# A change to a kernel

A Trainium2 kernel in raw Bass. Each change is traced through the code before it is run; then its result is given, and at the end why.

## The inputs

From the reference program:

~~~python
D_MODEL = 1024
BATCH = 1
SEQ = 2048
DEPTH = 1
D_MIX = D_MODEL
A_WIDTH = D_MIX // 2
A_GROUPS = 4
A_CH = A_WIDTH // A_GROUPS
CHUNK = 128
SB_WIDTH = D_MIX - A_WIDTH
SB_HEADS = 8
SB_HEAD_DIM = SB_WIDTH // SB_HEADS
QBLK = 128
IN_WIDTH = 2 * A_WIDTH + 3 * SB_WIDTH
MEM_LEN = 256
X_HEADS = 4
X_HEAD_DIM = D_MODEL // X_HEADS
N_GROUPS = 4
EXPERTS_PER_GROUP = 8
N_EXPERTS = N_GROUPS * EXPERTS_PER_GROUP
TOP_K = 2
D_EXPERT = D_MODEL // 2
MOE_BLOCK = 128
EPS = 1e-6
kernel_name = "hybrid_gmlp_stickbreak_hiermoe_trunk"
_drawn_inputs = setup_inputs
def setup_inputs(seed: int = 0) -> dict:
    key = jax.random.key(seed)
    ks = jax.random.split(key, 32)
    f32 = jnp.float32
    n = lambda k, shape, s: jax.random.normal(k, shape, f32) * s
    gain = lambda k, shape: 1.0 + 0.05 * jax.random.normal(k, shape, f32)
    L, D = DEPTH, D_MODEL
    return {
        "x": jax.random.normal(ks[0], (BATCH, SEQ, D), f32),
        "mem": jax.random.normal(ks[1], (BATCH, MEM_LEN, D), f32),
        "norm_mix": gain(ks[2], (L, D)),
        "w_in": n(ks[3], (L, D, IN_WIDTH), D ** -0.5),
        "v_norm": gain(ks[4], (L, A_GROUPS, A_CH)),
        "w_spatial": n(ks[5], (L, A_GROUPS, CHUNK, CHUNK), CHUNK ** -0.5),
        "b_spatial": gain(ks[6], (L, A_GROUPS, CHUNK)),
        "out_norm_a": gain(ks[7], (L, A_WIDTH)),
        "out_norm_b": gain(ks[8], (L, SB_WIDTH)),
        "w_out": n(ks[9], (L, D_MIX, D), D_MIX ** -0.5),
        "norm_cross": gain(ks[10], (L, D)),
        "norm_mem": gain(ks[11], (L, D)),
        "w_xq": n(ks[12], (L, D, D), D ** -0.5),
        "w_xk": n(ks[13], (L, D, D), D ** -0.5),
        "w_xv": n(ks[14], (L, D, D), D ** -0.5),
        "w_xo": n(ks[15], (L, D, D), D ** -0.5),
        "norm_moe": gain(ks[16], (L, D)),
        "w_group": n(ks[17], (L, D, N_GROUPS), D ** -0.5),
        "b_group": n(ks[18], (L, N_GROUPS), 0.01),
        "w_router": n(ks[19], (L, D, N_EXPERTS), D ** -0.5),
        "b_router": n(ks[20], (L, N_EXPERTS), 0.01),
        "w1": n(ks[21], (L, N_EXPERTS, D, D_EXPERT), D ** -0.5),
        "w3": n(ks[22], (L, N_EXPERTS, D, D_EXPERT), D ** -0.5),
        "w2": n(ks[23], (L, N_EXPERTS, D_EXPERT, D), D_EXPERT ** -0.5),
        "norm_final": gain(ks[24], (D,)),
    }
def setup_inputs(seed=0):
    import zlib
    import numpy as np
    out = dict(_drawn_inputs(seed))
    spreads = {}
    factors = {'norm_cross': 5.245,
     'norm_mem': 4.79,
     'b_group': 33.108,
     'b_router': 33.081,
     'norm_moe': 5.006}
    for name, (base, spread) in spreads.items():
        noise = np.random.default_rng([zlib.crc32(name.encode()), seed]).standard_normal(out[name].shape)
        drawn = base * np.exp(spread * noise) if base else spread * noise
        out[name] = __import__('jax').numpy.asarray(drawn.astype(out[name].dtype))
    for name, factor in factors.items():
        out[name] = (out[name] * factor).astype(out[name].dtype)
    return out
~~~

## The kernel

This version passes the check below. Parts that the changes do not touch are left out, as marked.

~~~python
import numpy as np
import concourse.bass as bass
from concourse import mybir
from concourse.alu_op_type import AluOpType as ALU
from contextlib import ExitStack
ACT = mybir.ActivationFunctionType
AX = mybir.AxisListType
F32 = mybir.dt.float32
F32R = mybir.dt.float32r
BF16 = mybir.dt.bfloat16
I32 = mybir.dt.int32
U32 = mybir.dt.uint32
P = 128
BANK = 512
EPS = 1e-6
class Scope:
# ... lines 17 to 25 left out
    def two_views(self, name, shape):
        at = self.next_at()
        cut = self.sbuf(name, shape, F32R)
# ... lines 29 to 35 left out
    def sem(self, name):
        self.sems.append(self.nc.alloc_semaphore(f"{self.stage}_{name}"))
        return self.sems[-1]
def as_f32(tile):
    return tile.bitcast(F32)
# ... lines 41 to 44 left out
def wait_past(engine, sem, count):
    if not isinstance(count, int) or count > 0:
        engine.wait_ge(sem, count)
def project(nc, x, gain, w_in, v_gain, w_spatial, b_spatial, out_gain, ident, half, ident_bf, above, first_heads, qt, kt, v, ya, parked):
    tokens, width = x.shape
    tiles, rows = tokens // P, width // P
    groups, chan = v_gain.shape
    per = BANK // P
# ... lines 53 to 60 stand in the diff
        if a + 2 < per:
            order.append(("turn", a + 2))
    for quad in range(quads):
        products = [(c, quad, f) for c in ((Q, K, V) if quad == quads - 1 else (Q, K) if quad == 0 else (V, Q, K)) for f in range(per)]
        turns = [("turn", per * (quad + 1) + a) for a in range(per)] if quad < quads - 1 else []
# ... lines 66 to 74 left out
    n_units = len(units)
    Z_SLOTS, X_SLOTS, OUT_SLOTS = 4, 3, 3
    with ExitStack() as stack:
# ... lines 78 to 84 left out
        h_hi = s.sbuf("h_hi", [P, 2, rows, BANK], F32R)
        h_lo = s.sbuf("h_lo", [P, 2, rows, BANK], F32R)
        at = s.next_at()
        xs = s.sbuf("xs", [P, X_SLOTS, width])
# ... lines 89 to 92 left out
        u_act = s.over("u_act", [P, 2, BANK], F32, at + 16 * BANK)
        at = s.next_at()
        gains = s.sbuf("gains", [P, width])
        v_act = s.over("v_act", [P, BANK], F32, at)
# ... lines 97 to 109 left out
        z_ps = s.psum("z_ps", [P, Z_SLOTS, BANK])
# ... lines 111 to 117 left out
        squared, meaned, rooted, h_done, ht_done, hh_done, hl_done = (
            s.sem(n) for n in ("squared", "meaned", "rooted", "h_done", "ht_done", "hh_done", "hl_done"))
        z_done, qk_hi, qk_lo, v_copied = (s.sem(n) for n in ("z_done", "qk_hi", "qk_lo", "v_copied"))
        consts_loaded, spatial_loaded, spatial_masked, spatial_t, spatial_ready = (
            s.sem(n) for n in ("consts_loaded", "spatial_loaded", "spatial_masked", "spatial_t", "spatial_ready"))
        u_done, v_done, v_squared, v_meaned, v_rooted, v_scaled, v_ready = (
            s.sem(n) for n in ("u_done", "v_done", "v_squared", "v_meaned", "v_rooted", "v_scaled", "v_ready"))
        mixed, gate_done, y_squared, y_meaned, y_rooted, y_done = (
# ... lines 126 to 134 left out
        with nc.Block() as block:
            @block.sync
            def _(sp):
                def load_x(t):
                    sp.dma_start(xs[:, t % X_SLOTS], x[t * P:(t + 1) * P, :]).then_inc(x_loaded[t % X_SLOTS], 16)
                def load_w(c):
                    for r in range(rows):
                        sp.dma_start(w_raw[slot_of[c]][:, r], w_in[r * P:(r + 1) * P, c * BANK:(c + 1) * BANK]
                                     ).then_inc(w_loaded[slot_of[c]][r], 16)
# ... lines 144 to 154 left out
                def park(quad):
                    sp.wait_ge(hl_done, per * (quad + 1))
                    for part, h in enumerate((h_hi, h_lo)):
                        sp.dma_start(parked[quad, part], as_f32(h[:, quad % 2].rearrange("p r t -> p (r t)"))).then_inc(parked_out[quad % 2], 16)
                def fetch(quad):
                    for part, h in enumerate((h_hi, h_lo)):
                        sp.dma_start(as_f32(h[:, quad % 2].rearrange("p r t -> p (r t)")), parked[quad, part]).then_inc(parked_in[quad % 2], 16)
# ... lines 162 to 167 left out
                for step in order:
                    if step[0] == "turn":
                        t = step[1]
                        if t + X_SLOTS < tiles:
                            sp.wait_ge(ht_done, t + 1)
                            load_x(t + X_SLOTS)
                        continue
# ... lines 175 to 184 stand in the diff
                        sp.dma_start(v_gains[:], v_gain.rearrange("g c -> (g c)").partition_broadcast(P)).then_inc(consts_loaded, 16)
                        sp.dma_start(out_gains[:], out_gain.partition_broadcast(P)).then_inc(consts_loaded, 16)
# ... lines 187 to 197 left out
                for m in range(tiles):
                    if m == per:
                        sp.wait_ge(z_done, n_units + 2 * per)
# ... lines 201 to 244 left out
            def _(act):
# ... lines 246 to 249 left out
                def high_h(t):
# ... lines 251 to 255 left out
                    for part in range(2):
                        cut = slice(part * rows // 2, (part + 1) * rows // 2)
                        last = nc.scalar.copy(h_hi[:, quad % 2, cut, in_quad(t)], ht_ps[:, cut])
                    last.then_inc(hh_done, 1)
                def cut_w(c, these):
                    i = slot_of[c]
                    for r in these:
                        act.wait_ge(w_loaded[i][r], 32 if c in (U, G) else 16)
                        nc.scalar.copy(w_hi[i][:, r], w_raw[i][:, r]).then_inc(w_hi_done, 1)
                def take(n):
# ... lines 266 to 271 left out
                    else:
                        done = heads_before[n]
                        wait_past(act, qk_stored[done % OUT_SLOTS], 16 * (done // OUT_SLOTS))
                        nc.scalar.activation(qk_out[:, done % OUT_SLOTS, 0], z_ps[:, n % Z_SLOTS], ACT.Copy,
                                             scale=head_dim ** -0.5 if c == Q else 1.0).then_inc(qk_hi, 1)
# ... lines 277 to 279 left out
                for step in order:
                    if step[0] == "turn":
# ... lines 282 to 288 left out
                        if t == 2:
                            cut_w(Q, range(rows))
                        if t == 3:
                            cut_w(K, range(rows))
# ... lines 293 to 301 stand in the diff
                    nc.scalar.activation(junk[:, m % 2, 0:BANK], gated[:], ACT.Square, accum_out=y_stat[:, 0:1]).then_inc(y_squared, 1)
# ... lines 303 to 315 stand in the diff
                def norm(t):
# ... lines 317 to 319 left out
                    nc.vector.scalar_tensor_tensor(out=xs[:, t % X_SLOTS], in0=xs[:, t % X_SLOTS], scalar=stat[:, t, 2:3], in1=gains[:],
                                                   op0=ALU.mult, op1=ALU.mult).then_inc(h_done, 1)
                def low_h(t):
                    dve.wait_ge(hh_done, t + 1)
                    for part in range(2):
                        cut = slice(part * rows // 2, (part + 1) * rows // 2)
                        last = nc.vector.tensor_tensor(h_lo[:, t // per % 2, cut, in_quad(t)], ht_ps[:, cut],
                                                       as_f32(h_hi[:, t // per % 2, cut, in_quad(t)]), ALU.subtract)
                    last.then_inc(hl_done, 1)
                def cut_w(c, these):
                    i = slot_of[c]
                    for r in these:
                        dve.wait_ge(w_hi_done, cut_order.index(c) * rows + r + 1)
                        nc.vector.tensor_tensor(w_lo[i][:, r], w_raw[i][:, r], as_f32(w_hi[i][:, r]), ALU.subtract).then_inc(w_lo_done, 1)
                def take(n):
# ... lines 335 to 340 left out
                    nc.vector.scalar_tensor_tensor(out=low, in0=z_ps[:, n % Z_SLOTS], scalar=head_dim ** -0.5 if c == Q else 1.0, in1=high,
                                                   op0=ALU.mult, op1=ALU.subtract).then_inc(qk_lo, 1)
# ... lines 343 to 345 left out
                for step in order:
                    if step[0] == "turn":
# ... lines 348 to 354 left out
                        if t == 2:
                            cut_w(Q, range(rows))
                        if t == 3:
                            cut_w(K, range(rows))
# ... lines 359 to 367 stand in the diff
                    for g in range(groups):
                        last = nc.vector.scalar_tensor_tensor(
                            out=gated[:, g * P:(g + 1) * P], in0=mix_ps[:, g], scalar=bias[:, g:g + 1],
                            in1=u_act[:, m % 2, g * P:(g + 1) * P], op0=ALU.add, op1=ALU.mult)
                    last.then_inc(gate_done, 1)
# ... lines 373 to 384 left out
                for m in range(tiles):
                    if m:
                        dve.wait_ge(u_done, m)
                        gate(m - 1)
                    dve.wait_ge(v_done, m + 1)
                    nc.vector.tensor_tensor(v_sq[:], v_act[:], v_act[:], ALU.mult).then_inc(v_squared, 1)
# ... lines 391 to 395 left out
                    nc.vector.tensor_tensor(by_group(v_sq[:]), by_group(v_act[:]), per_group(v_stat[:, 2]), ALU.mult).then_inc(v_scaled, 1)
                    dve.wait_ge(v_scaled, m + 1)
                    wait_past(dve, mixed, m)
                    nc.vector.tensor_tensor(v_norm[:], v_sq[:], v_gains[:], ALU.mult).then_inc(v_ready, 1)
                    if m:
                        norm_y(m - 1)
                gate(tiles - 1)
                norm_y(tiles - 1)
            @block.tensor
            def _(pe):
                def turn(t):
                    pe.wait_ge(h_done, t + 1)
                    wait_past(pe, hl_done, t)
                    for r in range(rows):
                        last = nc.tensor.transpose(ht_ps[:, r], xs[:, t % X_SLOTS, r * P:(r + 1) * P], ident)
                    last.then_inc(ht_done, 1)
                def bank_free(n):
                    if n < Z_SLOTS:
# ... lines 414 to 420 stand in the diff
                        pe.wait_ge(qk_lo, heads_before[past] + 1)
                def by_features(n):
                    c, quad, f = units[n]
                    i, cols = slot_of[c], slice(f * P, (f + 1) * P)
                    pe.wait_ge(hl_done, per * (quad + 1))
                    bank_free(n)
                    for r in range(rows):
                        if quad == 0 and f == 0:
                            pe.wait_ge(w_lo_done, cut_order.index(c) * rows + r + 1)
                        last = split_product(nc.tensor, z_ps[:, n % Z_SLOTS], w_hi[i][:, r, cols], w_lo[i][:, r, cols],
                                             h_hi[:, quad % 2, r], h_lo[:, quad % 2, r], r == 0, r == rows - 1)
                    last.then_inc(z_done, 1)
                def by_tokens(n, t, c, first):
                    i, quad = slot_of[c], t // per
                    bank_free(n)
                    for r in range(rows):
                        if first:
                            pe.wait_ge(w_lo_done, cut_order.index(c) * rows + r + 1)
                        last = split_product(nc.tensor, z_ps[:, n % Z_SLOTS], h_hi[:, quad % 2, r, in_quad(t)], h_lo[:, quad % 2, r, in_quad(t)],
                                             w_hi[i][:, r], w_lo[i][:, r], r == 0, r == rows - 1)
                    last.then_inc(z_done, 1)
                def mix(m):
                    pe.wait_ge(v_ready, m + 1)
                    wait_past(pe, gate_done, m)
# ... lines 445 to 448 left out
                for step in order:
                    if step[0] == "turn":
                        turn(step[1])
                    elif step[0] == V:
                        t = per * step[1] + step[2]
                        pe.wait_ge(hl_done, t + 1)
                        by_tokens(number[step], t, V, t == 0)
                    else:
                        by_features(number[step])
                for m, t in enumerate(gate_tiles):
# ... lines 459 to 475 stand in the diff
        self.head_dim, self.tokens, self.per, self.chunks = head_dim, tokens, BANK // P, tokens // BANK
# ... lines 477 to 507 left out
def attend_stick(nc, qt, kt, v, loads, out_loads, ident, ident_bf, above, yb_t):
    pairs, head_dim, tokens = qt.shape[0], qt.shape[2] // 2, qt.shape[3]
    tiles = tokens // P
# ... lines 511 to 519 left out
    n_units = len(units)
# ... lines 521 to 524 left out
    SLOTS, W_SLOTS, T_SLOTS, LEFTS = 4, 8, 6, 4
    SCAN_AT, WEIGHT_AT, T_AT, AV_AT, OUT_AT = 1, 2, 4, 6, 7
    with ExitStack() as stack:
# ... lines 528 to 534 left out
        z_ps = s.psum("z_ps", [P, SLOTS, BANK])
# ... lines 536 to 538 left out
        z_done, leave_done, take_done, scanned, weight_done = (
            s.sem(n) for n in ("z_done", "leave_done", "take_done", "scanned", "weight_done"))
# ... lines 541 to 546 left out
        with nc.Block() as block:
# ... lines 548 to 585 left out
            def _(pe):
# ... lines 587 to 609 left out
                def gather_values(n):
# ... lines 611 to 618 left out
                    for b in range(blocks):
                        for side in range(2):
                            cut = slice(side * head_dim, (side + 1) * head_dim)
# ... lines 622 to 663 left out
            def _(dve):
# ... lines 665 to 677 left out
                def copy_turned(n):
                    dve.wait_ge(t_done, n + 1)
                    if n >= T_SLOTS:
                        dve.wait_ge(av_done, past(n - T_SLOTS))
                    blocks = units[n][4] // P
                    nc.vector.tensor_copy(weight_t[:, n % T_SLOTS, 0:blocks], t_ps[:, n % 2, 0:blocks]).then_inc(copied_dve, 1)
                for n in range(n_units + T_AT):
                    if 0 <= n - SCAN_AT < n_units:
# ... lines 686 to 692 stand in the diff
        s = Scope(nc, stack, "mem")
# ... lines 694 to 698 left out
        z_ps = s.psum("z_ps", [P, 4, BANK])
        rest_loaded, wv_loaded = s.sem("rest_loaded"), [s.sem(f"wv_loaded{i}") for i in range(2)]
        t_done, t_act, t_dve, z_done, z_act, z_dve = (s.sem(n) for n in ("t_done", "t_act", "t_dve", "z_done", "z_act", "z_dve"))
        products = [("k", n) for n in range(rows // 2)] + [("v", n) for n in range(rows // 2)]
        def target(kind, n):
            return (key_t if kind == "k" else value_t)[:, 2 * n:2 * n + 2].rearrange("p r m -> p (r m)")
        with nc.Block() as block:
            @block.sync
            def _(sp):
                sp.dma_start(wk_rest[:], w_k[early * P:, :].rearrange("(r p) c -> p r c", p=P)).then_inc(rest_loaded, 16)
                for i in range(2):
# ... lines 710 to 715 stand in the diff
            @block.scalar
            def _(act):
                act.wait_ge(t_done, 1)
                nc.scalar.copy(m_t[:, :, 0:P], t_ps[:, 0]).then_inc(t_act, 1)
                for n, (kind, at) in enumerate(products):
                    if n % 2 == 0:
                        act.wait_ge(z_done, n + 1)
                        nc.scalar.copy(target(kind, at), z_ps[:, n % 4]).then_inc(z_act, 1)
            @block.vector
            def _(dve):
                dve.wait_ge(t_done, 2)
                nc.vector.tensor_copy(m_t[:, :, P:2 * P], t_ps[:, 1]).then_inc(t_dve, 1)
                for n, (kind, at) in enumerate(products):
                    if n % 2 == 1:
                        dve.wait_ge(z_done, n + 1)
                        nc.vector.tensor_copy(target(kind, at), z_ps[:, n % 4]).then_inc(z_dve, 1)
# ... lines 732 to 755 left out
class OutLoads:
    SLOTS = 3
    def __init__(self, s, ya, yb_gain, w_out, x):
        self.ya, self.gain, self.w_out, self.x = ya, yb_gain, w_out, x
        self.rows, self.width = w_out.shape[0] // P, w_out.shape[1]
# ... lines 761 to 763 left out
        self.xs = s.sbuf("out_xs", [P, self.SLOTS, self.width])
# ... lines 765 to 780 left out
class MemLoads:
    EARLY = 5
    def __init__(self, s, nc, mem, gain, w_k):
        self.mem, self.gain, self.w_k = mem, gain, w_k
        self.slots, self.width = mem.shape
        self.tiles, self.rows = self.slots // P, self.width // P
# ... lines 787 to 789 left out
        self.gains = s.over("mem_gains", [P, self.width], F32, self.at + self.tiles * size)
# ... lines 791 to 796 stand in the diff
        sp.dma_start(self.gains[:], self.gain.partition_broadcast(P)).then_inc(self.loaded, 16)
        sp.dma_start(self.wk[:], self.w_k[0:self.EARLY * P, :].rearrange("(r p) c -> p r c", p=P)).then_inc(self.wk_loaded, 16)
# ... lines 799 to 813 left out
def project_out(nc, loads, yb_t, memory, ident, half, x1):
    tokens, width = x1.shape
    tiles, rows, pairs = tokens // P, width // P, yb_t.shape[1]
# ... lines 817 to 819 left out
    with ExitStack() as stack:
# ... lines 821 to 829 left out
        z_ps = s.psum("z_ps", [P, 4, BANK])
        t_ps = s.psum("t_ps", [P, 2, rows - pairs, P])
        sum_ps = s.psum("sum_ps", [P, tiles])
        assert nc.sbuf_base <= memory.at
        w_lo, w_raw, ys, xs = loads.w_lo, loads.w_raw, loads.ys, loads.xs
        ones_set, w_hi_done, w_lo_done = s.sem("ones_set"), s.sem("w_hi_done"), s.sem("w_lo_done")
# ... lines 836 to 842 stand in the diff
        def of_b(t):
            return yb_t[:, :, t * P:(t + 1) * P]
        with nc.Block() as block:
            @block.sync
            def _(sp):
                for t in range(tiles):
                    if t == 1:
                        memory.load_first(sp)
                    if t + loads.SLOTS < tiles:
                        sp.wait_ge(t_done, t + 1)
                        loads.load_y(sp, t + loads.SLOTS)
                    sp.wait_ge(added, 4 * t + 4)
                    sp.dma_start(x1[t * P:(t + 1) * P, :], xs[:, t % loads.SLOTS]).then_inc(stored[t % loads.SLOTS], 16)
# ... lines 856 to 863 stand in the diff
                for t in range(tiles):
                    pool.wait_ge(meaned, t + 1)
                    nc.gpsimd.tensor_tensor(stat[:, t, 1:2], stat[:, t, 0:1], half[:, 0:1], ALU.pow).then_inc(rooted, 1)
                    if t == MEMORY_AT:
                        memory.root(nc, pool, half)
            @block.scalar
            def _(act):
                def high_b(t):
                    wait_past(act, z_done, 4 * (t - 1))
                    nc.scalar.copy(y_hi[:, t % 2, from_b], of_b(t)).then_inc(b_hi, 1)
# ... lines 874 to 876 left out
                def high_a(t):
                    act.wait_ge(t_done, t + 1)
                    nc.scalar.copy(y_hi[:, t % 2, from_a], t_ps[:, t % 2]).then_inc(a_hi, 1)
                def cut_w(these):
                    for r, bank in these:
                        act.wait_ge(loads.w_loaded[r], 16)
                        if r >= rows - pairs:
                            act.wait_ge(loads.gains_loaded, 16)
                            cut = nc.scalar.activation(w_hi[:, r, banks[bank]], w_raw[:, r, banks[bank]], ACT.Copy,
                                                       scale=loads.gains[:, r - rows + pairs:r - rows + pairs + 1])
                        else:
                            cut = nc.scalar.copy(w_hi[:, r, banks[bank]], w_raw[:, r, banks[bank]])
                        cut.then_inc(w_hi_done, 1)
# ... lines 890 to 903 left out
            def _(dve):
# ... lines 905 to 917 left out
                def cut_w(these, nth):
                    for n, (r, bank) in enumerate(these):
                        dve.wait_ge(w_hi_done, nth + n + 1)
                        raw, high, low = (w[:, r, banks[bank]] for w in (w_raw, w_hi, w_lo))
                        if r >= rows - pairs:
                            cut = nc.vector.scalar_tensor_tensor(out=low, in0=raw, scalar=loads.gains[:, r - rows + pairs:r - rows + pairs + 1],
                                                                 in1=as_f32(high), op0=ALU.mult, op1=ALU.subtract)
                        else:
                            cut = nc.vector.tensor_tensor(low, raw, as_f32(high), ALU.subtract)
                        cut.then_inc(w_lo_done, 1)
# ... lines 928 to 1008 left out
        self.xs = s.sbuf("cross_xs", [P, 2, w_q.shape[1]])
# ... lines 1010 to 1022 left out
def attend_memory(nc, x1, gain_q, ahead, key_t, value_t, gain_moe, w_group, w_router, b_group, b_router,
                  ident, half, x2, hm, logits):
    tokens, width = x1.shape
    tiles, rows = tokens // P, width // P
# ... lines 1027 to 1031 left out
    with ExitStack() as stack:
# ... lines 1033 to 1039 left out
        xs, work = ahead.xs, ahead.work
        h_hi, h_lo = s.sbuf("h_hi", [P, rows, P], F32R), s.sbuf("h_lo", [P, rows, P], F32R)
        p_parts = s.sbuf("p_parts", [P, 2, rows, P], F32R)
        wq_t = s.sbuf("wq_t", [P, 2, rows, P])
        p_sb, x2_sb, hm_sb = work[:, 0], work[:, 1], work[:, 2]
# ... lines 1045 to 1050 left out
        h_ps = s.psum("h_ps", [P, rows, P])
        s_ps = s.psum("s_ps", [P, rows, P])
        z_ps = s.psum("z_ps", [P, width])
# ... lines 1054 to 1064 left out
        halves = [slice(0, rows // 2), slice(rows // 2, rows)]
        banks = [slice(0, BANK), slice(BANK, 2 * BANK)]
        def rounds(engine, step):
            for b in range(-2, 3):
                step(b, b % 2)
            with engine.Fori(0, (tiles - 8) // 2) as j:
                step(2 * j + 3, 1)
# ... lines 1072 to 1077 stand in the diff
            @block.sync
            def _(sp):
                def load_x(t, slot):
                    sp.dma_start(xs[:, slot], x1[bass.ds(t * P, P), :]).then_inc(x_loaded[slot], 16)
# ... lines 1082 to 1130 left out
            def _(act):
                nc.scalar.preload_act_table(ACT.Exp)
                def copy_wt(n):
                    act.wait_ge(wt_done, n + 1)
                    wait_past(act, sk_done, n - 1)
                    nc.scalar.copy(wq_t[:, n % 2, halves[0]], h_ps[:, halves[0]]).then_inc(wt_act, 1)
                def square(t, slot, nth):
                    act.wait_ge(x_loaded[slot], 16 * nth)
# ... lines 1139 to 1144 stand in the diff
                    if n + 1 < rows:
                        copy_wt(n + 1)
                    act.wait_ge(sk_done, n + 1)
# ... lines 1148 to 1153 stand in the diff
                    last.then_inc(vo_cut, 1)
                    if n == rows - 2:
                        square(0, 0, 1)
                def step(b, slot):
                    if there(b, 0):
# ... lines 1159 to 1163 left out
                    if there(b, -1):
                        act.wait_ge(added, b)
                        act.wait_ge(squared, b + 2 if there(b, 2) else tiles)
                        wait_past(act, hm_done, b - 1)
                        nc.scalar.activation(junk[:], x2_sb, ACT.Square, accum_out=m_stat[:, 0:1]).then_inc(m_squared, 1)
                    if there(b, 3):
                        square(b + 3, 1 - slot, (b + 3) // 2 + 1)
                    if there(b, -1):
                        act.wait_ge(tm_done, b)
                        wait_past(act, logit_done, b - 1)
# ... lines 1174 to 1185 stand in the diff
                        for h in range(heads):
                            cut = slice(h * slots, (h + 1) * slots)
                            last = nc.scalar.activation(p_sb[:, cut], z_ps[:, cut], ACT.Exp,
# ... lines 1189 to 1192 left out
            def _(dve):
                def norm(t, slot):
# ... lines 1195 to 1197 left out
                    nc.vector.tensor_scalar(xs[:, slot], xs[:, slot], stat[:, 2:3], None, ALU.mult).then_inc(h_done, 1)
                def copy_wt(n):
# ... lines 1200 to 1205 stand in the diff
                    if n + 1 < rows:
                        copy_wt(n + 1)
                    dve.wait_ge(sk_cut, n + 1)
                    for bank in banks:
# ... lines 1210 to 1215 stand in the diff
                    last.then_inc(vo_ready, 1)
                    if n == rows - 2:
                        norm(0, 0)
                dve.wait_ge(consts_loaded, 80)
                def step(b, slot):
                    if there(b, -1):
# ... lines 1222 to 1226 left out
                    if there(b, 0):
# ... lines 1228 to 1230 left out
                        last.then_inc(pl_done, 1)
                    if there(b, -1):
# ... lines 1233 to 1235 left out
                        wait_past(dve, tm_done, b - 1)
                        wait_past(dve, hm_stored, 16 * (b - 1))
                        nc.vector.scalar_tensor_tensor(out=hm_sb, in0=x2_sb, scalar=m_stat[:, 2:3], in1=m_gains[:],
                                                       op0=ALU.mult, op1=ALU.mult).then_inc(hm_done, 1)
                    if there(b, 3):
                        norm(b + 3, 1 - slot)
                    if there(b, 1):
                        dve.wait_ge(scored, b + 2)
# ... lines 1244 to 1254 stand in the diff
                        dve.wait_ge(inverted, b + 2)
                        weights = p_sb.rearrange("p (h m) -> p h m", h=heads)
                        nc.vector.tensor_tensor(weights, weights, soft_stat[:, 3].unsqueeze(2).broadcast_to([P, heads, slots]),
                                                ALU.mult).then_inc(p_done, 1)
                    if there(b, -1):
# ... lines 1260 to 1264 left out
            def _(pe):
                def transposes(out, of, done):
                    for r in range(rows):
                        last = nc.tensor.transpose(out[:, r], of[:, r * P:(r + 1) * P], ident)
                    last.then_inc(done, 1)
                def turn_wq(n):
                    pe.wait_ge(wq_loaded[n % 2], 16 * (n // 2 + 1))
# ... lines 1272 to 1277 stand in the diff
                        turn_wq(n + 1)
                    pe.wait_ge(wt_act, n + 1)
                    pe.wait_ge(wt_dve, n + 1)
                    wait_past(pe, sk_ready, n)
                    for h in range(heads):
                        for r in range(per_head):
# ... lines 1284 to 1289 stand in the diff
                    for bank in banks:
                        for r in range(per_head):
                            last = nc.tensor.matmul(x_ps[:, bank], value_t[:, per_head * h + r, at:at + P],
# ... lines 1293 to 1298 stand in the diff
                        if isinstance(b, int) and b == -1:
                            pe.wait_ge(sk_ready, rows)
                        wait_past(pe, exped, b + 1)
                        for bank in banks:
                            for r in range(rows):
# ... lines 1304 to 1318 stand in the diff
                        pe.wait_ge(pl_done, b + 1)
                        wait_past(pe, added, b)
                        for bank in banks:
                            for r in range(rows):
# ... lines 1323 to 1328 stand in the diff
                            pe.wait_ge(hl_done, b + 3)
                        elif isinstance(b, int) and b > tiles - 2:
                            pe.wait_ge(logit_out, b - 1)
                        for r in range(rows):
                            last = nc.tensor.matmul(h_ps[:, 0, 0:n_logit], hm_t[:, r], w_logit[:, r], start=r == 0, stop=r == rows - 1)
# ... lines 1334 to 1341 left out
        self.tiles, self.blocks = tiles, blocks
# ... lines 1343 to 1349 left out
        self.before = s.sbuf("before", [P, P], BF16)
# ... lines 1351 to 1367 left out
        self.rows, self.h_rows = self.width // P, self.hidden // P
# ... lines 1369 to 1411 left out
    tiles, n_logit = logits.shape[1], logits.shape[2]
# ... lines 1413 to 1533 left out
                link(nc.vector.tensor_copy(dest_part[:, 0], dest_row[:]), "rows")
# ... lines 1535 to 1597 left out
class FinishLoads:
    GROUP = 4
    def __init__(self, s, x2, gain):
        self.s, self.x2, self.gain = s, x2, gain
        self.tiles, self.width = x2.shape[0] // P, x2.shape[1]
# ... lines 1603 to 1605 left out
        self.xs = self.s.over("end_xs", [P, self.tiles, self.width], F32, store.at)
# ... lines 1607 to 1615 left out
    rows, h_rows = store.rows, store.h_rows
# ... lines 1617 to 1627 left out
        h_hi, h_lo = s.sbuf("h_hi", [P, h_rows, P], F32R), s.sbuf("h_lo", [P, h_rows, P], F32R)
# ... lines 1629 to 1632 left out
        h_ps = s.psum("h_ps", [P, h_rows, P])
# ... lines 1634 to 1724 left out
                def high_x(b):
                    act.wait_ge(xt_done, b + 1)
                    if not isinstance(b, int) or b:
                        act.wait_ge(up_done, b)
                    for part in range(2):
                        cut = slice(part * rows // 2, (part + 1) * rows // 2)
                        last = nc.scalar.copy(x_hi[:, cut], x_ps[:, cut])
                    last.then_inc(xh_done, 1)
# ... lines 1733 to 1769 left out
                def low_x(b):
                    dve.wait_ge(xh_done, b + 1)
                    for part in range(2):
                        cut = slice(part * rows // 2, (part + 1) * rows // 2)
                        last = nc.vector.tensor_tensor(x_lo[:, cut], x_ps[:, cut], as_f32(x_hi[:, cut]), ALU.subtract)
                    last.then_inc(xl_done, 1)
# ... lines 1776 to 1850 left out
    tiles, width, GROUP = loads.tiles, loads.width, loads.GROUP
    gains, xs, gains_loaded, x_loaded = loads.gains, loads.xs, loads.gains_loaded, loads.x_loaded
# ... lines 1853 to 1857 left out
        stored = [s.sem(f"stored{i}") for i in range(GROUP)]
# ... lines 1859 to 1901 left out
def build_trunk(nc, x, mem, norm_mix, w_in, v_norm, w_spatial, b_spatial, out_norm_a, out_norm_b, w_out, norm_cross, norm_mem,
                w_xq, w_xk, w_xv, w_xo, norm_moe, w_group, b_group, w_router, b_router, w1, w3, w2, norm_final, out):
    tokens, width = x.shape[1], x.shape[2]
    tiles, rows, slots = tokens // P, width // P, mem.shape[1]
# ... lines 1906 to 1917 left out
    with ExitStack() as stack:
        s = Scope(nc, stack, "all")
        ident, half = s.sbuf("ident", [P, P]), s.sbuf("half", [P, 8])
# ... lines 1921 to 1926 left out
        with ExitStack() as before_moe:
            b = Scope(nc, before_moe, "pre")
            logits = b.sbuf("logits", [P, tiles, n_group + experts])
            consts = RouteConstants(b, tiles, experts, n_blocks + 3)
            memory = MemLoads(b, nc, mem[0], norm_mem[0], w_xk[0])
            with ExitStack() as mixing:
# ... lines 1933 to 1938 left out
                out_loads = OutLoads(m, ya, out_norm_b[0], w_out[0], x[0])
                attend_stick(nc, qt, kt, v, first_heads, out_loads, ident[:], ident_bf[:], above[:], yb_t)
                project_out(nc, out_loads, yb_t, memory, ident[:], half, x1)
            with ExitStack() as crossing:
# ... lines 1943 to 1949 stand in the diff
            finish.over_weights(store)
            route(nc, logits, n_group, consts, store, ident[:], slot_rows, slot_gates, block_end, block_expert, block_kind)
            run_experts(nc, store, finish, slot_rows, slot_gates, block_end, block_expert, block_kind, n_blocks, ident[:], x2)
# ... lines 1953 to 1969 left out
~~~

## The check

Each version is built for the chip and then run in the instruction-level simulator with its race detector on. The run must end, and the outputs must be finite and agree with the reference within bounds. A version can fail by a data race, a semaphore race, a deadlock, NaN or inf, wrong values, a read of memory that it has not written, or a refusal by the build. The simulator fills memory that was never written with NaN and refuses most reads of bytes that still belong to an earlier tile.

## Change 1, to the kernel above

~~~diff
--- before.py
+++ after.py
@@ -53,8 +53,8 @@
     quads = tiles // per
     pairs, head_dim = qt.shape[0], qt.shape[2] // 2
     U, G, Q, K, V = range(5)
-    slot_of = {V: 2, Q: 0, K: 1, U: 0, G: 1}
-    cut_order = [V, Q, K, U, G]
+    slot_of = {V: 2, Q: 0, K: 1, G: 0, U: 1}
+    cut_order = [V, Q, K, G, U]
     order = [("turn", 0), ("turn", 1)]
     for a in range(per):
         order.append((V, 0, a))
@@ -175,10 +175,10 @@
                     n = number[step]
                     if step == (K, quads - 1, 0):
                         sp.wait_ge(z_done, number[(Q, quads - 1, per - 1)] + 1)
-                        load_w(U)
+                        load_w(G)
                     if step == (V, quads - 1, 0):
                         sp.wait_ge(z_done, number[(K, quads - 1, per - 1)] + 1)
-                        load_w(G)
+                        load_w(U)
                     if step == (V, quads - 1, 1):
                         sp.wait_ge(ht_done, tiles)
                         sp.dma_start(ws_raw[:], w_spatial.rearrange("g t s -> t g s")).then_inc(spatial_loaded, 16)
@@ -293,9 +293,9 @@
                         continue
                     take(number[step])
                     if step == (K, quads - 1, per - 1):
+                        cut_w(G, range(rows))
+                    if step == (V, quads - 1, 1):
                         cut_w(U, range(rows))
-                    if step == (V, quads - 1, 1):
-                        cut_w(G, range(rows))
                 nc.scalar.preload_act_table(ACT.Gelu_apprx_tanh)
                 def square_y(m):
                     act.wait_ge(gate_done, m + 1)
@@ -303,13 +303,13 @@
                 for m in range(tiles):
                     n = n_units + 2 * m
                     act.wait_ge(z_done, n + 1)
-                    wait_past(act, gate_done, m - 1)
-                    nc.scalar.activation(u_act[:, m % 2], z_ps[:, n % Z_SLOTS], ACT.Gelu_apprx_tanh).then_inc(u_done, 1)
-                    act.wait_ge(z_done, n + 2)
                     wait_past(act, v_scaled, m)
-                    nc.scalar.activation(v_act[:], z_ps[:, (n + 1) % Z_SLOTS], ACT.Gelu_apprx_tanh).then_inc(v_done, 1)
+                    nc.scalar.activation(v_act[:], z_ps[:, n % Z_SLOTS], ACT.Gelu_apprx_tanh).then_inc(v_done, 1)
                     if m:
                         square_y(m - 1)
+                    act.wait_ge(z_done, n + 2)
+                    wait_past(act, gate_done, m - 1)
+                    nc.scalar.activation(u_act[:, m % 2], z_ps[:, (n + 1) % Z_SLOTS], ACT.Gelu_apprx_tanh).then_inc(u_done, 1)
                 square_y(tiles - 1)
             @block.vector
             def _(dve):
@@ -359,9 +359,9 @@
                         continue
                     take(number[step])
                     if step == (K, quads - 1, per - 1):
+                        cut_w(G, range(rows))
+                    if step == (V, quads - 1, 1):
                         cut_w(U, range(rows))
-                    if step == (V, quads - 1, 1):
-                        cut_w(G, range(rows))
                 def gate(m):
                     dve.wait_ge(mixed, m + 1)
                     wait_past(dve, y_done, m)
@@ -414,7 +414,7 @@
                         return
                     past = n - Z_SLOTS
                     if past >= n_units:
-                        pe.wait_ge(v_done if (past - n_units) % 2 else u_done, (past - n_units) // 2 + 1)
+                        pe.wait_ge(u_done if (past - n_units) % 2 else v_done, (past - n_units) // 2 + 1)
                     elif units[past][0] == V:
                         pe.wait_ge(v_copied, values_before[past] + 1)
                     else:
@@ -459,17 +459,17 @@
                     n, quad = n_units + 2 * m, t // per
                     if quad < 2 and t % per == 0:
                         pe.wait_ge(parked_in[quad % 2], 32)
-                    by_tokens(n, t, U, m == 0)
+                    by_tokens(n, t, G, m == 0)
                     if m == 0:
                         pe.wait_ge(spatial_masked, 1)
                         for g in range(groups):
                             last = nc.tensor.transpose(mix_ps[:, g], ws_raw[:, g], ident)
                         last.then_inc(spatial_t, 1)
-                    by_tokens(n + 1, t, G, m == 0)
                     if m == 1:
                         pe.wait_ge(spatial_ready, 1)
                     if m:
                         mix(m - 1)
+                    by_tokens(n + 1, t, U, m == 0)
                 mix(tiles - 1)
 class StickLoads:
     def __init__(self, s, heads, head_dim, tokens):
@@ -686,7 +686,7 @@
                         scan(n - SCAN_AT)
                     if 0 <= n - T_AT < n_units and by_dve[n - T_AT]:
                         copy_turned(n - T_AT)
-def project_memory(nc, loads, w_k, w_v, ident, consts, key_t, value_t, ahead):
+def project_memory(nc, loads, w_k, w_v, ident, consts, key_t, value_t, ahead, out_tiles):
     slots, width = loads.slots, loads.width
     tiles, rows, early = slots // P, width // P, loads.EARLY
     with ExitStack() as stack:
@@ -710,6 +710,8 @@
                     cut = slice(i * rows // 2, (i + 1) * rows // 2)
                     sp.dma_start(wv[:, cut], w_v.rearrange("(r p) c -> p r c", p=P)[:, cut]).then_inc(wv_loaded[i], 16)
                 ahead.load_first(sp)
+                for i in range(OutLoads.SLOTS):
+                    sp.wait_ge(loads.x1_stored[i], 16 * len(range(i, out_tiles, OutLoads.SLOTS)))
             @block.gpsimd
             def _(pool):
                 consts.build(nc, pool)
@@ -791,6 +793,7 @@
         self.wk = s.over("mem_wk", [P, self.EARLY, self.width], F32, self.at + (self.tiles + 1) * size)
         self.stat = s.sbuf("mem_stat", [P, self.tiles, 4])
         self.loaded, self.wk_loaded = s.sem("mem_loaded"), s.sem("mem_wk_loaded")
+        self.x1_stored = [s.sem(f"x1_stored{i}") for i in range(OutLoads.SLOTS)]
         self.squared, self.meaned, self.rooted, self.normed = (s.sem(f"mem_{n}") for n in ("squared", "meaned", "rooted", "normed"))
     def load_first(self, sp):
         sp.dma_start(self.ms[:], self.mem.rearrange("(n p) d -> p n d", p=P)).then_inc(self.loaded, 16)
@@ -836,7 +839,7 @@
         b_hi, b_lo, a_hi, a_lo, t_done = (s.sem(n) for n in ("b_hi", "b_lo", "a_hi", "a_lo", "t_done"))
         squared, summed, totalled, meaned, rooted = (s.sem(n) for n in ("squared", "summed", "totalled", "meaned", "rooted"))
         z_done, added = s.sem("z_done"), s.sem("added")
-        stored = [s.sem(f"stored{i}") for i in range(loads.SLOTS)]
+        stored = memory.x1_stored
         row_order = [*range(rows - pairs, rows), *range(rows - pairs)]
         def cuts(bank):
             return [(r, bank) for r in row_order]
@@ -856,8 +859,6 @@
                     if t >= 1 and t - 1 + loads.SLOTS < tiles:
                         sp.wait_ge(stored[(t - 1) % loads.SLOTS], 16 * ((t - 1) // loads.SLOTS + 1))
                         loads.load_x(sp, t - 1 + loads.SLOTS)
-                for i in range(loads.SLOTS):
-                    sp.wait_ge(stored[i], 16 * len(range(i, tiles, loads.SLOTS)))
             @block.gpsimd
             def _(pool):
                 nc.gpsimd.memset(ones[:], 1.0).then_inc(ones_set, 1)
@@ -1072,6 +1073,8 @@
                 step(2 * j + 4, 0)
             for b in range(tiles - 5, tiles + 1):
                 step(b, b % 2)
+        def is_first(b):
+            return isinstance(b, int) and b == -2
         def there(b, lag):
             return not isinstance(b, int) or 0 <= b + lag < tiles
         with nc.Block() as block:
@@ -1139,6 +1142,12 @@
                     wait_past(act, h_done, t)
                     wait_past(act, m_squared, t - 3)
                     nc.scalar.activation(junk[:], xs[:, slot], ACT.Square, accum_out=stat[:, 0:1]).then_inc(squared, 1)
+                def high_x(t):
+                    act.wait_ge(ht_done, t + 1)
+                    wait_past(act, scored, t)
+                    for cut in halves:
+                        last = nc.scalar.copy(h_hi[:, cut], h_ps[:, cut])
+                    last.then_inc(hh_done, 1)
                 copy_wt(0)
                 act.wait_ge(gains_loaded, 16)
                 for n in range(rows):
@@ -1148,6 +1157,8 @@
                     for bank in banks:
                         last = nc.scalar.activation(sk_hi[:, n, bank], z_ps[:, bank], ACT.Copy, scale=q_gains[:, n:n + 1])
                     last.then_inc(sk_cut, 1)
+                    if n == rows - 1:
+                        high_x(0)
                     act.wait_ge(vo_done, n + 1)
                     for bank in banks:
                         last = nc.scalar.copy(vo_hi[:, n, bank], x_ps[:, bank])
@@ -1174,12 +1185,8 @@
                         for cut in halves:
                             last = nc.scalar.copy(hm_t[:, cut], s_ps[:, cut])
                         last.then_inc(mt_out, 1)
-                    if there(b, 2):
-                        act.wait_ge(ht_done, b + 3)
-                        wait_past(act, scored, b + 2)
-                        for cut in halves:
-                            last = nc.scalar.copy(h_hi[:, cut], h_ps[:, cut])
-                        last.then_inc(hh_done, 1)
+                    if there(b, 2) and not is_first(b):
+                        high_x(b + 2)
                     if there(b, 1):
                         act.wait_ge(negated, b + 2)
                         wait_past(act, tp_done, b + 1)
@@ -1200,6 +1207,11 @@
                     dve.wait_ge(wt_done, n + 1)
                     wait_past(dve, sk_done, n - 1)
                     nc.vector.tensor_copy(wq_t[:, n % 2, halves[1]], h_ps[:, halves[1]]).then_inc(wt_dve, 1)
+                def low_x(t):
+                    dve.wait_ge(hh_done, t + 1)
+                    for cut in halves:
+                        last = nc.vector.tensor_tensor(h_lo[:, cut], h_ps[:, cut], as_f32(h_hi[:, cut]), ALU.subtract)
+                    last.then_inc(hl_done, 1)
                 copy_wt(0)
                 dve.wait_ge(gains_loaded, 16)
                 for n in range(rows):
@@ -1210,6 +1222,8 @@
                         last = nc.vector.scalar_tensor_tensor(out=sk_lo[:, n, bank], in0=z_ps[:, bank], scalar=q_gains[:, n:n + 1],
                                                               in1=as_f32(sk_hi[:, n, bank]), op0=ALU.mult, op1=ALU.subtract)
                     last.then_inc(sk_ready, 1)
+                    if n == rows - 1:
+                        low_x(0)
                     dve.wait_ge(vo_cut, n + 1)
                     for bank in banks:
                         last = nc.vector.tensor_tensor(vo_lo[:, n, bank], x_ps[:, bank], as_f32(vo_hi[:, n, bank]), ALU.subtract)
@@ -1244,11 +1258,8 @@
                         nc.vector.tensor_reduce(soft_stat[:, 0], z_ps[:].rearrange("p (h m) -> p h m", h=heads), AX.X, ALU.max).then_inc(maxed, 1)
                         dve.wait_ge(maxed, b + 2)
                         nc.vector.tensor_scalar(soft_stat[:, 1], soft_stat[:, 0], -scale, None, ALU.mult).then_inc(negated, 1)
-                    if there(b, 2):
-                        dve.wait_ge(hh_done, b + 3)
-                        for cut in halves:
-                            last = nc.vector.tensor_tensor(h_lo[:, cut], h_ps[:, cut], as_f32(h_hi[:, cut]), ALU.subtract)
-                        last.then_inc(hl_done, 1)
+                    if there(b, 2) and not is_first(b):
+                        low_x(b + 2)
                     if there(b, 1):
                         dve.wait_ge(exped, b + 2)
                         nc.vector.reciprocal(soft_stat[:, 3], soft_stat[:, 2]).then_inc(inverted, 1)
@@ -1272,6 +1283,9 @@
                     wait_past(pe, wt_act, n)
                     wait_past(pe, wt_dve, n)
                     transposes(h_ps, xs[:, n % 2], wt_done)
+                def turn_x(t, slot):
+                    pe.wait_ge(h_done, t + 1)
+                    transposes(h_ps, xs[:, slot], ht_done)
                 turn_wq(0)
                 for n in range(rows):
                     if n + 1 < rows:
@@ -1284,6 +1298,8 @@
                             last = nc.tensor.matmul(z_ps[:, h * slots:(h + 1) * slots], wq_t[:, n % 2, per_head * h + r],
                                                     key_t[:, per_head * h + r], start=r == 0, stop=r == per_head - 1)
                     last.then_inc(sk_done, 1)
+                    if n == rows - 1:
+                        turn_x(0, 0)
                     h, at = n // per_head, n % per_head * P
                     pe.wait_ge(wo_loaded[h % 2], 16 * (h // 2 + 1))
                     wait_past(pe, vo_ready, n)
@@ -1293,6 +1309,13 @@
                                                     work[:, (per_head * h + r) % 4, bank], start=r == 0, stop=r == per_head - 1)
                     last.then_inc(vo_done, 1)
                 pe.wait_ge(consts_loaded, 80)
+                def turn_hm(b):
+                    pe.wait_ge(hm_done, b)
+                    if there(b, 0):
+                        pe.wait_ge(pl_done, b + 1)
+                    transposes(s_ps, hm_sb, tm_done)
+                def is_last(b):
+                    return isinstance(b, int) and b == tiles - 1
                 def step(b, slot):
                     if there(b, 1):
                         pe.wait_ge(hl_done, b + 2)
@@ -1304,15 +1327,11 @@
                                 last = split_product(nc.tensor, z_ps[:, bank], h_hi[:, r], h_lo[:, r], sk_hi[:, r, bank], sk_lo[:, r, bank],
                                                      r == 0, r == rows - 1)
                         last.then_inc(scored, 1)
-                    if there(b, -1):
-                        pe.wait_ge(hm_done, b)
-                        if there(b, 0):
-                            pe.wait_ge(pl_done, b + 1)
-                        transposes(s_ps, hm_sb, tm_done)
-                    if there(b, 2):
-                        pe.wait_ge(h_done, b + 3)
+                    if there(b, -1) and not is_last(b):
+                        turn_hm(b)
+                    if there(b, 2) and not is_first(b):
                         wait_past(pe, logit_out, b - 1)
-                        transposes(h_ps, xs[:, slot], ht_done)
+                        turn_x(b + 2, slot)
                     if there(b, 0):
                         if isinstance(b, int) and b == 0:
                             pe.wait_ge(vo_ready, rows)
@@ -1323,6 +1342,8 @@
                                 last = split_product(nc.tensor, x_ps[:, bank], p_hi[:, r], p_lo[:, r], vo_hi[:, r, bank], vo_lo[:, r, bank],
                                                      r == 0, r == rows - 1)
                             last.then_inc(xo_done, 1)
+                    if is_last(b):
+                        turn_hm(b)
                     if there(b, -1):
                         pe.wait_ge(mt_out, b)
                         if there(b, 2):
@@ -1943,7 +1964,7 @@
                 c = Scope(nc, crossing, "kv")
                 key_t, value_t = c.sbuf("key_t", [P, rows, slots]), c.sbuf("value_t", [P, rows, slots])
                 ahead = CrossLoads(c, w_xq[0], w_xo[0])
-                project_memory(nc, memory, w_xk[0], w_xv[0], ident[:], consts, key_t, value_t, ahead)
+                project_memory(nc, memory, w_xk[0], w_xv[0], ident[:], consts, key_t, value_t, ahead, tiles)
                 attend_memory(nc, x1, norm_cross[0], ahead, key_t, value_t, norm_moe[0], w_group[0], w_router[0],
                               b_group[0], b_router[0], ident[:], half, x2, hm, logits)
             store = ExpertStore(Scope(nc, before_moe, "moe"), w1[0], w3[0], w2[0], hm)
~~~

### Trace

1. Hunks in the diff's order.
 - `slot_of`, `cut_order`: G takes weight slot 0, U slot 1; cuts go V, Q, K, G, U.
 - SP: `load_w(G)` first, then `load_w(U)`.
 - ACT and DVE: the `cut_w` calls are swapped to match.
 - ACT gating loop: `v_act`/`v_done` from unit n, `square_y(m - 1)`, then `u_act`/`u_done` from unit n+1.
 - PE `bank_free`: parity of `v_done`/`u_done` swapped.
 - PE gating loop: G product, `mix(m - 1)`, then U product.
 - `project_memory` gains `out_tiles` and final SP waits on `x1_stored`; `MemLoads` owns these semaphores; `project_out` uses them as `stored` and loses its final waits.
 - `attend_memory`: `high_x`, `low_x`, `turn_x` for tile 0 move into the last weight round; `turn_hm` at b = tiles-1 moves behind the output product.
 - `build_trunk` passes `tiles`.

2. Weight slots. Is Q's slot still in use when G arrives? `sp.wait_ge(z_done, number[(Q, quads - 1, per - 1)] + 1)` precedes `load_w(G)`, which fills slot 0, Q's old slot. The K wait precedes `load_w(U)`, slot 1. Cuts wait for 32 in `w_loaded[i][r]`. In `w_hi_done` and `w_lo_done`, index 3 is G and index 4 is U, and both engines cut G after (K, quads-1, per-1) and U after (V, quads-1, 1). Columns come from `c * BANK`, so G and U keep their own columns. This part agrees.

3. PSUM slots in the gating loop. Unit n = n_units + 2m is now G and is read by the `v_act` activation. For m = 2, n - 4 = n_units, parity 0, and PE waits `v_done` >= 1; n+1 gives parity 1 and `u_done` >= 1. For m = 15 these are `v_done` >= 14 and `u_done` >= 14. The parity matches the readers. For m = 0 and 1 the old unit branches apply.

4. Is there a cycle between PE, ACT and DVE? Trip m = 0: PE makes G, transposes `ws_raw`, makes U. ACT writes `v_act`, `v_done` = 1, then `u_act[0]`, `u_done` = 1. DVE passes `v_done` >= 1 and raises `v_ready` = 1. Trip m = 1: PE makes G, passes `spatial_ready`, runs `mix(0)` on `v_ready` >= 1, then makes U. DVE passes `u_done` >= 1 and runs `gate(0)` on `mixed` >= 1. ACT writes `v_act` after `v_scaled` >= 1, then `square_y(0)` on `gate_done` >= 1. PE's `mix(0)` needs nothing from ACT's trip 1. Middle trip m = 8 goes the same way: `mix(7)` needs `v_ready` >= 8 and `gate_done` >= 7. The spatial preparation lines are left out, but its transposes stay between the two products of trip 0. No cycle appears.

5. Overwrites. `v_act` is rewritten after `v_scaled` >= m, which follows DVE's last read of it in trip m-1. `u_act[m % 2]` is rewritten after `gate_done` >= m-1, so `gate(m-2)`, which read that slot, has finished. Both write-after-read orders hold.

6. Read after write of `u_act`. For m = 1..15 DVE runs `dve.wait_ge(u_done, m)` before `gate(m - 1)`, which covers tiles 0 to 14. What orders `gate(tiles - 1)` after the loop? `gate` waits only for `dve.wait_ge(mixed, m + 1)` and `wait_past(dve, y_done, m)`. The old code had no `u_done` >= 16 wait either, but DVE had seen `v_done` >= 16, and the v activation followed the u activation on ACT. The Trainium skill's page on TensorE states that ACT is strict FIFO, and its PSUM page that an engine-attached increment fires on completion; the old order came from there.

7. The same place with new numbers. On ACT at m = 15: the v activation gives `v_done` = 16; `square_y(14)` gives `y_squared` = 15; then `z_done` >= n_units + 32 and `gate_done` >= 14 are waited for, and only then is `u_act[:, 1]` written with `u_done` = 16. `v_done` >= 16 now says nothing of this write.

8. Could another wait supply it?
 - `mixed` = 16 comes from PE's `mix(15)`, which waits `v_ready` >= 16 and `gate_done` >= 15. PE's U product before it waits `bank_free`, that is `u_done` >= 14. PE never waits for 16.
 - `v_ready` = 16 descends from `v_done` = 16.
 - `norm_y(14)` has left-out lines, but the statistic it consumes is `y_squared` = 15, raised before the u activation on ACT.
 - `y_done` >= 15 belongs to tile 14's normalisation.
 
 So DVE's `in1=u_act[:, m % 2, ...]` in `gate(15)` reads slot 1 unordered against ACT's write of slot 1. After PE ends the U product, ACT's 512-column Gelu and PE's `mix(15)` can run side by side, so the overlap is close in time too. A losing schedule leaves tile 13's values in slot 1. The missing edge holds on every schedule.

9. x1 stores. DRAM: the last stores are waited for on SP in `project_memory` as 16 * 6, 16 * 5, 16 * 5 for slots 0, 1, 2, before `attend_memory` loads x1. SBUF: stores of tiles 13 to 15 read `out_xs`, freed with the `mixing` scope, while `key_t`, `value_t` and `ahead` are allocated in the next scope and `ahead.load_first(sp)` is issued before the new waits. Whether these addresses meet `out_xs` depends on left-out allocations. This is a second possible race, not settled by the printed lines.

10. Tile 0 hoist in `attend_memory`. PE in round 7 has passed `wt_act` >= 8 and `wt_dve` >= 8, so `h_ps` is free for `turn_x(0, 0)`. It waits `h_done` >= 1, raised by `norm(0, 0)` in DVE's round 6, which needs only PE's round 6. ACT then meets `ht_done` >= 1, copies to `h_hi`; DVE meets `hh_done` >= 1 and fills `h_lo`. `is_first(-2)` removes exactly the old tile 0 calls; counts for tile 1 at b = -1 are `ht_done` 2 and `hh_done` 2. Order and counts hold.

11. `turn_hm(15)` behind the output product. The product needs `pl_done` >= 16 and `added` >= 15; DVE gives `added` 15 in step 14 and `hm_done` 15 in step 15 after `pl_done` 16. Nothing DVE needs before those comes from the moved transposes. `mt_out` >= 15 is waited for after them. No hang shows.

12. Weighing. The swap leaves the last `gate` without any order against the last `u_act` write; the missing edge is in the first stage and certain. The possible `out_xs` overlap comes later and is of the same kind. Stale values would follow from the same race, but the detector should report it first. The forecast is a data race on `u_act` between ACT and DVE.

Verdict before the run: it fails with a data race (chance of passing: 4 in 100).

### Result

The version failed with a data race.

~~~text
RaceCondition: Single-core race (core 0)
READ(proj_u_act_64) without proper synchronization with prior op WRITE(proj_u_act_64) which is Activation instruction #184, but this READ is only synchronized with Activation instructions through #183.
Prior Instruction I-856 : ACT Activation wait:S[proj_gate_done]>=14 out=[dt.float32@proj_u_act_64_set+512:[[1024, 128], [1, 512]]] in=[dt.float32@proj_z_ps_set+1536:[[2048, 128], [1, 512]], 0, 1, 0] func=ActivationFunctionType.Gelu_apprx_tanh  update:S[proj_u_done]++1
Current Instruction I-1477 : DVE TensorScalarPtr wait:S[proj_y_done]>=15 out=[dt.float32@proj_gated_set:[[512, 128], [1, 128]]] in=[dt.float32@proj_mix_ps_set:[[512, 128], [1, 128]], dt.float32@proj_bias_set:[[4, 128], [1, 1]], dt.float32@proj_u_act_64_set+512:[[1024, 128], [1, 128]]] op0=AluOpType.add reverse0=False op1=AluOpType.mult reverse1=False apply_transpose=False is_tensor_scalar_addr=False is_scalar_tensor_tensor=True is_tensor_tensor_scan=False negate_second_output=False 
~~~

## Trying a fix

Step 6 found this fault: instruction I-1477 is the read in `gate(15)` of slot 1 of `proj_u_act_64`, I-856 the write at m = 15. DVE's knowledge ends at Activation #183, the write is #184. The missing edge is a wait for `u_done` >= 16.

~~~diff
--- before.py
+++ after.py
@@ -400,4 +400,5 @@
                     if m:
                         norm_y(m - 1)
+                dve.wait_ge(u_done, tiles)
                 gate(tiles - 1)
                 norm_y(tiles - 1)
~~~

ACT raises `u_done` 16 times, so the wait for 16 is reachable, and the last write needs only the last U product and `gate_done` >= 14, nothing from `gate(15)`. The in-loop waits cover the other tiles. The remaining risk is step 9: the last stores to x1 may still read `out_xs` while the next scope writes the same bytes. That rests on left-out allocations and could show as a second race. Chance of passing: 72 in 100.

The patched version passed the check.

The run confirms that the added wait orders the last read of `u_act` and that no second fault shows in the check; the patched version was not run on a chip. The patch cures the fault and keeps the whole change, giving up only the freedom of `gate(15)` to start before the last u write completes, which it never had correctly. The try's sentence on what the last write needs leaves one wait out: `square_y(14)` stands before that write on ACT and waits for `gate_done` >= 15, which `gate(14)` raises; still nothing there waits for `gate(15)`. The try's remark on `out_xs` rests on left-out allocations; the pass does not settle them.

## Why change 1 failed

A DVE read of what ACT wrote needs a wait that covers the write, directly or through other waits; the message reports that this read has none. Before the change, `v_done` >= 16 also covered the sixteenth u write, which ACT issued first, on an engine that the Trainium skill's TensorE page calls strict FIFO.

A chip could be harmed too: no wait there holds DVE back until this write has completed, and it could read the values of tile 13. Not run.

The trace in hindsight. The forecast was right. Steps 6 to 8 decided it: no final `u_done` wait, `v_done` = 16 raised before the last u write, and no path through `mixed`.

Step 11's "`added` 15 in step 14" rests on left-out DVE lines; the printed guards `there(b, -1)` make step 15 likelier, and the absence of a hang does not depend on it. Step 9's doubt about `out_xs` rests on left-out allocations. The patched version keeps those lines unchanged, and the check reports no race there; the printed lines do not show why. Steps 2 to 5 and 10 closed risks in lines that the patched version also contains.

To carry over. When two writes on one engine swap order, look for readers that waited only on the semaphore of the write that came later before the swap. Check especially the call peeled off after the loop, since the loop's own wait stops one short of it.
